# A change to a kernel

A Trainium2 kernel in raw Bass. Each change is traced through the code before it is run; then its result is given, and at the end why.

## The inputs

From the reference program:

~~~python
D_MODEL = 1024
BATCH = 1
SEQ = 512
DEPTH = 1
N_BRANCH = 4
BR_WIDTH = 512
CONV_K = 4
NORM_EPS = 1e-6
GDN_HEADS = 4
GDN_DK = 128
GDN_DV = 128
GDN_CHUNK = 64
GLA_HEADS = 4
GLA_DK = 64
GLA_DV = 128
GLA_LOWRANK = 16
GLA_GATE_NORMALIZER = 16.0
GLA_CHUNK = 64
SSD_HEADS = 8
SSD_HEADDIM = 64
SSD_STATE = 128
SSD_GROUPS = 2
SSD_CHUNK = 64
NSA_HEADS = 8
NSA_KV_HEADS = 2
NSA_HEADDIM = 64
CMP_BLOCK = 32
CMP_STRIDE = 16
SEL_BLOCK = 64
SEL_TOPK = 16
WINDOW = 512
NSA_QBLOCK = 64
FORCED_SCORE = 1e4
GDN_QK = GDN_HEADS * GDN_DK
GDN_V = GDN_HEADS * GDN_DV
GLA_K = GLA_HEADS * GLA_DK
GLA_V = GLA_HEADS * GLA_DV
SSD_INNER = SSD_HEADS * SSD_HEADDIM
SSD_BC = SSD_GROUPS * SSD_STATE
NSA_Q = NSA_HEADS * NSA_HEADDIM
NSA_KV = NSA_KV_HEADS * NSA_HEADDIM
D_IN = sum(w for _, w in IN_SPLITS)
F32 = jnp.float32
_first_inputs = first_inputs
_narrow_inputs = first_inputs
N_MEM = 256
ATTN_HEADS = 8
ATTN_HEAD_DIM = D_MODEL // 16
RET_HEADS = 4
RET_QK_DIM = D_MODEL // 16
def setup_inputs(seed=0):
    out = dict(first_inputs(seed))
    for name, value in second_inputs(seed + 1).items():
        if name != "x":
            out[name + "_2"] = value
    return out
def setup_inputs(seed=0):
    import zlib
    import numpy as np
    out = dict(_drawn_inputs(seed))
    spreads = {}
    factors = {'mem_2': 6.192,
     'norm_mix_w_2': 8.0,
     'attn_q_norm_w_2': 8.0,
     'attn_k_norm_w_2': 8.0,
     'ret_decay_f_2': 47.648,
     'ret_decay_b_2': 47.968,
     'ret_gn_w_2': 8.0,
     'norm_mem_w_2': 8.0,
     'norm_memkv_w_2': 8.0,
     'w_mq_2': 7.453,
     'w_mkv_2': 5.737,
     'mem_q_norm_w_2': 8.0,
     'mem_k_norm_w_2': 8.0,
     'w_mo_2': 5.932,
     'norm_moe_w_2': 8.0,
     'w_group_2': 3.023,
     'w_router_2': 2.929,
     'w_exp_gate_2': 2.768}
    for name, (base, spread) in spreads.items():
        noise = np.random.default_rng([zlib.crc32(name.encode()), seed]).standard_normal(out[name].shape)
        drawn = base * np.exp(spread * noise) if base else spread * noise
        out[name] = jnp.asarray(drawn.astype(out[name].dtype))
    for name, factor in factors.items():
        out[name] = (out[name] * factor).astype(out[name].dtype)
    return out
~~~

## The kernel

This version passes the check below. Parts that the changes do not touch are left out, as marked.

~~~python
import itertools
import math
from contextlib import ExitStack
import numpy as np
import concourse.bass as bass
from concourse import mybir
F32 = mybir.dt.float32
F32R = mybir.dt.float32r
I32 = mybir.dt.int32
U32 = mybir.dt.uint32
ALU = mybir.AluOpType
ACT = mybir.ActivationFunctionType
AX = mybir.AxisListType
P = 128
# ... lines 15 to 17 left out
NT = SEQ // P
# ... lines 19 to 37 left out
N_EXPERTS = 32
N_GROUPS = 4
FF = 512
SLOTS = 64
# ... lines 42 to 108 left out
    def up(self, by=1):
        self.n += by
        return self.sem, by
    def at(self, k):
        return self.sem, self.base + k
    def now(self):
        return self.sem, self.n
class Core:
# ... lines 117 to 140 left out
    def sb(self, stack, name, shape, dt=F32):
        self.uid += 1
        return stack.enter_context(self.nc.sbuf_tensor(f"{name}_{self.uid}", shape, dt))
    def ps(self, stack, name, shape=(P, SEQ), dt=F32):
        self.uid += 1
        return stack.enter_context(self.nc.psum_tensor(f"{name}_{self.uid}", list(shape), dt))
# ... lines 147 to 159 left out
def sum_of(nc, out, pairs):
    for n, (lhsT, rhs) in enumerate(pairs):
        last = nc.tensor.matmul(out, lhsT, rhs, start=(n == 0), stop=(n == len(pairs) - 1))
    return last
# ... lines 164 to 168 left out
def placed(core, name, offset, shape, dt=F32):
    core.uid += 1
    return core.nc.alloc_sbuf_tensor_at(f"{name}_{core.uid}", shape, dt, offset=core.work + offset)
class Dense:
    SLOTS, HIGHS, WIDTH = 3, 2, 3072
    def __init__(self, core, stack, units):
        self.core, self.units = core, units
        self.at = {name: n for n, (name, _) in enumerate(units)}
        self.ring = core.sb(stack, "unit_ring", [P, self.SLOTS, self.WIDTH])
        self.low = core.nc.alloc_sbuf_tensor_at("unit_low", [P, self.SLOTS, self.WIDTH], F32R,
                                                offset=core.nc.sbuf_base - self.SLOTS * self.WIDTH * 4)
        self.high = core.sb(stack, "unit_high", [P, self.HIGHS, self.WIDTH], F32R)
        self.tails = [core.nc.sbuf_base - (self.HIGHS - i) * self.WIDTH * 4 + 8 * KB for i in range(-self.SLOTS, self.HIGHS)]
        self.bank = [core.ps(stack, f"dense{b}") for b in range(2)]
# ... lines 183 to 188 left out
    def tail(self, i, name, shape, offset=0):
# ... lines 190 to 209 left out
        _, k, c = self.units[n][1][part]
# ... lines 211 to 227 left out
        now, self.pieces_left = self.pieces_left[:count], self.pieces_left[count:]
# ... lines 229 to 253 left out
    def fill(self, emit, after=None):
# ... lines 255 to 264 left out
    def channels(self, n, part, col, src, kd=KD, ntok=SEQ, after=None, chunks=None):
# ... lines 266 to 281 left out
    def channels_by_half(self, n, part, col, src, kd=KD, after=None, chunks=None):
# ... lines 283 to 369 left out
        _, token, b = bank_fill
        @self.core.section.vector
        def _(dve):
            dve.wait_ge(*token)
            read(dve, self.bank[b]).then_inc(*self.core.vfree.up())
# ... lines 375 to 377 left out
        _, token, b = bank_fill
        @self.core.section.scalar
        def _(act):
            act.wait_ge(*token)
            read(act, self.bank[b]).then_inc(*self.core.afree.up())
# ... lines 383 to 412 left out
        _, token, b = got
# ... lines 414 to 441 left out
        S.chunk[name, c] = S.temp_free[b] = activated.now()
# ... lines 443 to 455 left out
def dense_z(core, ring, S, name, z, temps, halves=False):
# ... lines 457 to 485 left out
    S.z_ready = core.vfree.now()
# ... lines 487 to 489 left out
    S.zT_ready = {}
# ... lines 491 to 514 left out
def dense_merge(core, ring, S, n, merged, temps, halves=False):
    nc = core.nc
    gated, added = core.sig("gate_tanh"), core.sig("branch_added")
    for i in range(4):
        unit = ring.at[f"merge{n}_{i}"]
        for c in range(2):
# ... lines 521 to 524 left out
            t, part = temps[:, gb], temps[:, 2 + gb]
# ... lines 526 to 545 left out
            if n:
                product, before = core.vfree.now(), S.pool_chunk.get(chunk)
                @core.section.gpsimd
                def _(pool):
# ... lines 550 to 552 left out
                    nc.gpsimd.tensor_tensor(merged[:, chunk, :], merged[:, chunk, :], part, ALU.add).then_inc(*added.up())
# ... lines 554 to 557 left out
    S.yT_free = ring.filled.now()
# ... lines 559 to 561 left out
    S.gate_held = {}
# ... lines 563 to 579 left out
def last_merge(core, ring, S, merged, held, temps):
# ... lines 581 to 583 left out
    S.held_free = held_free
    def gate(chunk):
        unit = ring.at[f"merge3_gate{chunk // 2}"]
        _, token, b = ring.channels(unit, 0, chunk % 2 * P, S.hT)
        ring.round(3)
        at = b if chunk < 6 else None
        t, before = (temps[:, b], S.temp_free[b]) if chunk < 6 else (held[:, chunk - 4, :], held_free[chunk - 4])
        @core.section.scalar
        def _(act):
            act.wait_ge(*token)
            if before:
                act.wait_ge(*before)
            nc.scalar.activation(t, ring.bank[b][:], ACT.Tanh, scale=0.5).then_inc(*gated.up())
        ring.free[b] = gated.now()
        waiting[chunk] = t, gated.now(), at
        S.last_gate = token
        if chunk % 2:
            ring.finish(unit)
    def product(chunk):
        i = max(0, chunk // 2 - 1)
        unit = ring.at[f"merge3_branch{i}"]
        last = chunk in (3, 5, 7)
        _, token, b = ring.channels(unit, 0, (chunk if chunk < 4 else chunk % 2) * P, S.yT, kd=4, after=S.yT_ready)
# ... lines 607 to 609 left out
        part, part_free = temps[:, 2 + b], S.temp_free[2 + b]
        @core.section.vector
        def _(dve):
# ... lines 613 to 616 left out
            nc.vector.scalar_tensor_tensor(out=part, in0=t, scalar=1.0, in1=ring.bank[b][:], op0=ALU.add, op1=ALU.mult).then_inc(*core.vfree.up())
# ... lines 618 to 620 left out
        before = S.pool_chunk[chunk]
        @core.section.gpsimd
        def _(pool):
            pool.wait_ge(*taken)
            pool.wait_ge(*before)
            nc.gpsimd.tensor_tensor(merged[:, chunk, :], merged[:, chunk, :], part, ALU.add).then_inc(*added.up())
# ... lines 627 to 633 left out
    S.yT_free = ring.filled.now()
# ... lines 635 to 647 left out
def gdn_core(core, S, dec, y, qT, kT, vT, k, v, attnT, place, scratch):
    nc, ins, c = core.nc, core.ins, S.banks
    H, B = 4, 64
# ... lines 651 to 657 stand in the diff
    flat = [(qT[:, h, :], ("gdn_q%d" % (h // 2), h % 2)) for h in range(H)] + [(kT[:, h, :], ("gdn_k%d" % (h // 2), h % 2)) for h in range(H)]
    squared, summed = [], []
    def sum_squares(g):
        @section.tensor
        def _(pe):
            pe.wait_ge(*squared[g])
            S.take(pe, g % 2)
            nc.tensor.matmul(c[g % 2][:], core.ones, sq[:, g % 2, :], start=True, stop=True).then_inc(*products.up())
# ... lines 666 to 726 left out
            def _(act):
                act.wait_ge(*turned)
                nc.scalar.copy(dst, src).then_inc(*scalars.up())
# ... lines 730 to 732 left out
            def _(dve):
                dve.wait_ge(*turned)
                nc.vector.tensor_copy(dst, src).then_inc(*vectors.up())
# ... lines 736 to 749 left out
    def _(sp):
        at, _ = core.const_at["level0"]
        masks = ins["shape_constants"][:, at:at + 6 * P].rearrange("p (l n) -> p l n", n=P)
        for s in halves:
            sp.dma_start(level[s], masks[s, :, s]).then_inc(*core.dma.up(16))
            sp.dma_start(one_b[s], core.const("ident")[s, s]).then_inc(*core.dma.up(16))
    levels_landed = core.dma.now()
    scored, decayed = {}, {}
    def scores(t):
        rows, kk, qk = c[t % 2], c[2 + t % 2], c[4 + t % 2]
        tile = slice(t * P, (t + 1) * P)
        @section.tensor
        def _(pe):
            S.take(pe, t % 2, 2 + t % 2, 4 + t % 2)
            if t == 0:
# ... lines 765 to 771 stand in the diff
                last = nc.tensor.matmul(qk[:, h * P:(h + 1) * P], kT[:, h, tile], qT[:, h, tile], start=True, stop=True)
            last.then_inc(*products.up())
        got = products.now()
        dl, da, dq = (decays[t % 2][:, i, :] for i in range(3))
        before = decayed.get(t - 2)
        @section.vector
        def _(dve):
# ... lines 779 to 785 left out
            r, l, a = four(rows[:]), four(dl), four(da)
            link(nc.vector.tensor_tensor(l, strict[:].unsqueeze(1).to_broadcast([P, H, P]), r, ALU.subtract))
            link(nc.vector.tensor_tensor(a, causal[:].unsqueeze(1).to_broadcast([P, H, P]), r, ALU.add))
            link(nc.vector.tensor_tensor(l, l, hb(cum, t), ALU.add))
            nc.vector.tensor_tensor(a, a, hb(cum, t), ALU.subtract).then_inc(*vectors.up())
        spread = vectors.now()
        @section.scalar
        def _(act):
# ... lines 794 to 798 left out
            nc.scalar.activation(dq, rows[:], ACT.Exp).then_inc(*scalars.up())
# ... lines 800 to 802 left out
        def _(pool):
            q, l = qT[:, :, tile], four(dl)
            pool.wait_ge(*exped)
            nc.gpsimd.tensor_tensor(l, l, hb(beta, t), ALU.mult).then_inc(*pools.up())
# ... lines 807 to 810 left out
        dl, da, _ = (decays[t % 2][:, i, :] for i in range(3))
# ... lines 812 to 893 left out
    def update(j):
        lvl, t = jobs[j]
        @section.vector
        def _(dve):
            if lvl == 0:
# ... lines 899 to 902 left out
                nc.vector.tensor_tensor(invT_b[:, t], ones, first[j % 2], ALU.subtract).then_inc(*vectors.up())
# ... lines 904 to 906 left out
            if lvl < LEVELS - 1:
                nc.vector.tensor_tensor(invT_b[:, t], invT_b[:, t], second[j % 2], ALU.subtract)
                nc.vector.tensor_tensor(inv_b[:, t], inv_b[:, t], third[j % 2], ALU.subtract).then_inc(*vectors.up())
# ... lines 910 to 913 left out
            nc.vector.tensor_tensor(inv_b[s, t], inv_b[s, t], third[j % 2][s], ALU.subtract).then_inc(*vectors.up())
# ... lines 915 to 941 left out
        def _(dve):
            dve.wait_ge(*twice[j])
            nc.vector.memset(four(invT[:, t, :])[halves[1], :, halves[0]], 0.0)
            nc.vector.tensor_scalar(four(invT[:, t, :])[0:B, :, B:P], second[j % 2][0:B], -1.0, None, ALU.mult).then_inc(*vectors.up())
# ... lines 946 to 1006 left out
        def _(act):
            act.wait_ge(*solved[t])
            nc.scalar.copy(u[:, t, :], c[t % 2][:])
            nc.scalar.copy(wT[:, t, :], c[2 + t % 2][:]).then_inc(*scalars.up())
# ... lines 1011 to 1015 left out
    def _(dve):
        nc.vector.memset(state[:], 0.0).then_inc(*vectors.up())
# ... lines 1018 to 1029 left out
        read = products.now()
        @section.vector
        def _(dve):
            dve.wait_ge(*read)
            nc.vector.tensor_tensor(new[:, t % 2, :], u[:, t, :], c[4][:], ALU.subtract).then_inc(*vectors.up())
# ... lines 1035 to 1058 left out
        def _(act):
            act.wait_ge(*stepped)
            nc.scalar.copy(y[:, t, :], c[t % 2][:]).then_inc(*scalars.up())
# ... lines 1062 to 1064 left out
    S.core_done = [products.now(), vectors.now(), scalars.now(), pools.now()]
# ... lines 1066 to 1068 left out
    before = S.reduced.get(t - 2)
    @core.section.scalar
    def _(act):
        act.wait_ge(*S.y_tile[t])
        if before:
            act.wait_ge(*before)
        nc.scalar.activation(sq, y[:, t, :], ACT.Square).then_inc(*scalars.up())
    squared = scalars.now()
    @core.section.vector
    def _(dve):
        dve.wait_ge(*squared)
        nc.vector.tensor_reduce(S.head_sums[:, t * 4:(t + 1) * 4], sq.rearrange("p (h w) -> p h w", h=4), AX.X, ALU.add
                                ).then_inc(*vectors.up())
    S.reduced[t] = vectors.now()
def finish_branch(core, S, y, z, place, gain, heads, eps, banks, ahead=False):
    nc, c = core.nc, S.banks
    section = core.section
# ... lines 1086 to 1107 left out
        S.z_free = vectors.now()
# ... lines 1109 to 1115 left out
    def _(act):
        act.wait_ge(*summed)
        f = 1.0 if heads == 1 else 4.0
        nc.scalar.activation(sums, sums, ACT.Sqrt, scale=f / width, bias=eps[:, 0:1]).then_inc(*scalars.up())
    rooted = scalars.now()
    @section.vector
    def _(dve):
        dve.wait_ge(*rooted)
        nc.vector.reciprocal(sums, sums).then_inc(*vectors.up())
# ... lines 1125 to 1174 left out
        def _(dve):
            dve.wait_ge(*high)
            nc.vector.tensor_tensor(yT[:, 1, :, tile], src, yT[:, 0, :, tile], ALU.subtract).then_inc(*vectors.up())
        S.bank_free[b] = vectors.now()
# ... lines 1179 to 1185 left out
    section = core.section
# ... lines 1187 to 1198 left out
        def _(dve):
            dve.wait_ge(*got)
            nc.vector.tensor_tensor(gk[:, t, :], c[b][:, 0:256], b_gk[:], ALU.add).then_inc(*vectors.up())
        S.bank_free[b] = vectors.now()
# ... lines 1203 to 1205 left out
    def _(act):
        link = linker(act, core.achain)
        act.wait_ge(*added)
        link(nc.scalar.activation(mag[:], gk[:], ACT.Abs))
        nc.scalar.activation(mag[:], mag[:], ACT.Exp, scale=-1.0).then_inc(*scalars.up())
# ... lines 1211 to 1213 left out
    def _(act):
        act.wait_ge(*exped)
        nc.scalar.activation(mag[:], mag[:], ACT.Ln, bias=core.one[:, 0:1]).then_inc(*scalars.up())
    logged = scalars.now()
    @section.vector
    def _(dve):
        link = linker(dve, core.vchain)
        dve.wait_ge(*logged)
        link(nc.vector.scalar_tensor_tensor(out=gk[:], in0=gk[:], scalar=0.0, in1=mag[:], op0=ALU.min, op1=ALU.subtract))
        nc.vector.tensor_scalar(gk[:], gk[:], 1.0 / 16.0, None, ALU.mult).then_inc(*vectors.up())
    S.gk_ready = vectors.now()
    yield
def gla_core(core, S, y, qk, v, gk, place):
    nc, c = core.nc, S.banks
    H, DK, DV = 4, 64, 128
    section = core.section
# ... lines 1230 to 1235 left out
    dec = place("state_decay", 92 * KB + 3584 + 2048, [DK, NT * H])
# ... lines 1237 to 1241 left out
    def _(sp):
        for token in S.core_done:
            sp.wait_ge(*token)
        for i, name in enumerate(names):
            sp.dma_start(mats[:, i, :], core.const(name)).then_inc(*core.dma.up(16))
    landed = core.dma.now()
    @section.vector
    def _(dve):
        for token in S.core_done:
            dve.wait_ge(*token)
        nc.vector.memset(state[:], 0.0).then_inc(*vectors.up())
# ... lines 1253 to 1264 left out
    def _(act):
        for token in S.core_done:
            act.wait_ge(*token)
        act.wait_ge(*summed)
        nc.scalar.activation(dec[:], c[0][0:DK, 0:NT * H], ACT.Exp).then_inc(*scalars.up())
    S.bank_free[0] = decayed = scalars.now()
# ... lines 1271 to 1293 left out
        S.bank_free[0] = S.bank_free[1] = S.bank_free[2] = scalars.now()
# ... lines 1295 to 1318 left out
                def _(act):
                    act.wait_ge(*got)
                    nc.scalar.copy(facT[:, n, :], c[b][0:DK, :]).then_inc(*scalars.up())
# ... lines 1322 to 1324 left out
                def _(dve):
                    dve.wait_ge(*got)
                    nc.vector.tensor_copy(facT[:, n, :], c[b][0:DK, :]).then_inc(*vectors.up())
# ... lines 1328 to 1387 left out
        S.bank_free[2] = S.y_tile[t] = scalars.now()
# ... lines 1389 to 1391 left out
    S.core_done = [products.now(), vectors.now(), scalars.now()]
def ssd_core(core, S, dec, skip, y, x, Bt, bT, cT, place):
    nc, c = core.nc, S.banks
    H, HD = 8, 64
    section = core.section
    products, vectors, scalars = (core.sig(f"core_{n}") for n in ("products", "vectors", "scalars"))
    pools = core.sig("core_pools")
    decay = [place("decay", (72 + 4 * i) * KB, [P, H, P]) for i in range(2)]
    xdt = [place("x_dt", (80 + 2 * i) * KB, [P, SEQ]) for i in range(2)]
# ... lines 1401 to 1407 stand in the diff
    @section.vector
    def _(dve):
        for token in before:
            dve.wait_ge(*token)
        nc.vector.memset(state[:], 0.0).then_inc(*vectors.up())
    moved = vectors.now()
    stepped, weighed, ended = {}, {}, {}
    def scores(t):
        tile = slice(t * P, (t + 1) * P)
        @section.tensor
        def _(pe):
            S.take(pe, 0, 1, 2)
# ... lines 1420 to 1427 stand in the diff
        got = products.now()
        d = decay[t % 2]
        @section.vector
        def _(dve):
# ... lines 1432 to 1435 left out
            for half in range(2):
                link(nc.vector.tensor_tensor(d[:, 4 * half:4 * half + 4, :], c[half][:].rearrange("p (h c) -> p h c", h=4),
                                             causal[:].unsqueeze(1).to_broadcast([P, 4, P]), ALU.add))
            nc.vector.tensor_tensor(d[:], d[:], hb(cum, t, P), ALU.subtract).then_inc(*vectors.up())
        spread = S.bank_free[0] = S.bank_free[1] = vectors.now()
        @section.scalar
        def _(act):
            act.wait_ge(*spread)
            nc.scalar.activation(d[:], d[:], ACT.Exp).then_inc(*scalars.up())
        exped = scalars.now()
        @section.gpsimd
        def _(pool):
# ... lines 1448 to 1455 left out
            nc.gpsimd.tensor_tensor(per(xend[t % 2][:]), per(xdt[t % 2][:]), hb(e_rest, t, HD), ALU.mult).then_inc(*pools.up())
# ... lines 1457 to 1464 left out
        S.bank_free[2] = weighed[t] = vectors.now()
    def outputs(t, moved):
# ... lines 1467 to 1492 left out
        def _(dve):
# ... lines 1494 to 1504 left out
            nc.vector.tensor_tensor(y[:, t, :], y[:, t, :], part[:], ALU.add).then_inc(*vectors.up())
            S.moved = moving
        S.bank_free[3] = S.bank_free[4] = S.bank_free[5] = collected[t] = S.y_tile[t] = vectors.now()
# ... lines 1508 to 1517 left out
    S.core_done = [products.now(), vectors.now(), scalars.now(), pools.now()]
def dense_gla(core, ring, S, qk, v, names, halves=False):
# ... lines 1520 to 1538 left out
    nc, bank = core.nc, S.banks[5]
# ... lines 1540 to 1549 left out
    def _(act):
        act.wait_ge(*turned)
        nc.scalar.copy(dst, bank[:].rearrange("p (t n) -> p t n", t=NT)).then_inc(*scalars.up())
    S.bank_free[5] = scalars.now()
    return turned, scalars.now()
def dense_ssd_x(core, ring, S, x, xT, taps, bias, temps):
    def turn(chunk):
        name, c = f"ssd_x{chunk // 2}", chunk % 2
        S.conv_out_free[("ssd_x1", "ssd_b")[chunk // 2], c], S.ssd_x_ready = turn_chunk(
            core, S, xT[:, c, :], S.chunk[name, c], x[:, :, chunk * P:(chunk + 1) * P])
    chunk = 0
    for i in range(2):
        for _ in dense_conv(core, ring, S, f"ssd_x{i}", taps, bias, 2 * i, lambda c: xT[:, c, :], temps, False):
# ... lines 1563 to 1566 left out
    S.turn_last_x = lambda: turn(3)
def dense_ssd_bc(core, ring, S, Bt, bT, cT, taps, bias, temps):
    def turn(g):
        _, S.ssd_ready = turn_chunk(core, S, bT[:, g, :], S.chunk["ssd_b", g], Bt[:, :, g * P:(g + 1) * P])
    for c, _ in enumerate(dense_conv(core, ring, S, "ssd_b", taps, bias, 4, lambda c: bT[:, c, :], temps, False)):
# ... lines 1572 to 1575 left out
    for _ in dense_conv(core, ring, S, "ssd_c", taps, bias, 6, lambda c: cT[:, c, :], temps, False):
        yield
    turn(1)
    S.ssd_conv_ready = S.chunk["ssd_c", 1]
# ... lines 1580 to 1607 left out
        S.cmp_ready = ring.by_scalar(got, read)
# ... lines 1609 to 1615 left out
        S.nsa_keys_ready = ring.by_vector(got, lambda dve, bank: nc.vector.tensor_copy(kT[:], bank[:]))
# ... lines 1617 to 1627 left out
        S.nsa_values_ready = ring.by_vector(got, lambda dve, bank: nc.vector.tensor_copy(
            v[:], bank[:].rearrange("p (t g d) -> p t g d", t=NT, g=2)))
# ... lines 1630 to 1632 left out
    section = core.section
# ... lines 1634 to 1658 left out
    def _(act):
        act.wait_ge(*got)
        nc.scalar.copy(pb[:], c[0][0:HD, 0:2]).then_inc(*scalars.up())
    S.bank_free[0] = biased = scalars.now()
# ... lines 1663 to 1680 left out
    S.bank_free[1] = ready = scalars.now()
# ... lines 1682 to 1693 left out
    def _(dve):
        dve.wait_ge(*got)
        nc.vector.tensor_copy(kcmpT[:, 0:N_CMP], c[2][:, 0:N_CMP])
        nc.vector.tensor_copy(vcmp[0:N_CMP], c[3][0:N_CMP, 0:P].rearrange("p (g d) -> p g d", g=2)).then_inc(*vectors.up())
    S.bank_free[2] = S.bank_free[3] = S.compressed = vectors.now()
    yield
def nsa_attention(core, S, z, gates, qT, ksT, kwT, vs, vw, kcmpT, vcmp, place):
    nc, c = core.nc, S.banks
    HD = 64
    section = core.section
# ... lines 1704 to 1802 left out
    def turn(j, pe):
# ... lines 1804 to 1816 left out
    def keep(j, act):
        for f, heads in enumerate(fills[j], first_fill[j]):
# ... lines 1819 to 1821 left out
            cols, rows = len(heads) * chunks[j] * P, min(P, jobs[j]["n"])
            nc.scalar.copy(prT[0:rows, f % 4, 0:cols], t_bank[f % 2][0:rows, 0:cols]).then_inc(*turned.up())
            keep_token[f] = turned.now()
    def mix(j, pe):
# ... lines 1826 to 1834 left out
        for k in range(count):
            for i, half in enumerate(halves):
                f, at = place_of(j, i)
                rows, v = jobs[j]["v"][i][k]
# ... lines 1839 to 1851 left out
    for j in range(n + 3):
        if j < n and j % 12 == 0 and 2 <= j // 12 + 1 < 4 and j:
            tables(j // 12 + 1)
        @section.tensor
# ... lines 1856 to 1865 stand in the diff
                if j < n:
                    maximum(j, i, dve)
            if 1 <= j < n + 1:
# ... lines 1869 to 1880 left out
    S.bank_free[2] = S.bank_free[3] = turned.now()
    S.bank_free[4], S.bank_free[5] = gate_token[2], gate_token[3]
    S.gated = gate_token
    S.z_free = gated.now()
    S.core_done = [scored.now(), maxed.now(), exped.now(), scaled.now(), transposed.now(), turned.now(), mixed.now(), gated.now()]
def sparse_channels(core, S, y):
    nc, section = core.nc, core.section
    vectors, scalars = core.sig("core_vectors"), core.sig("core_scalars")
    for h in range(4):
        @section.scalar
        def _(act):
            act.wait_ge(*S.gated[h])
            act.wait_ge(*S.yT_free)
            nc.scalar.copy(S.yT[:, 0, h, :], y[:, h, :]).then_inc(*scalars.up())
        high = scalars.now()
        @section.vector
        def _(dve):
            dve.wait_ge(*high)
            nc.vector.tensor_tensor(S.yT[:, 1, h, :], y[:, h, :], S.yT[:, 0, h, :], ALU.subtract).then_inc(*vectors.up())
    S.yT_ready = vectors.now()
def small_chain(core, ring, S, w_small, w_pair, smallT, small, gkT, head_par, dec, temp):
    nc, c = core.nc, S.banks
    section = core.section
    products, vectors, scalars = (core.sig(f"core_{n}") for n in ("products", "vectors", "scalars"))
    rate, dt, cum, e_cum, e_rest, e_total, beta, gates = (dec[n] for n in ("rate", "dt", "cum", "e_cum", "e_rest", "e_total", "beta", "gates"))
    @section.scalar
    def _(act):
        act.wait_ge(*S.small_landed)
        nc.scalar.copy(w_pair[:, 0], w_small[:]).then_inc(*scalars.up())
    rounded = scalars.now()
    @section.vector
    def _(dve):
        dve.wait_ge(*rounded)
        nc.vector.tensor_tensor(w_pair[:, 1], w_small[:], w_pair[:, 0], ALU.subtract).then_inc(*vectors.up())
# ... lines 1915 to 1926 left out
    S.gkT_ready = here = ring.by_vector(got, read)
# ... lines 1928 to 1944 left out
    S.bank_free[5] = shifted = vectors.now()
# ... lines 1946 to 1958 left out
    def _(act):
        act.wait_ge(*exped)
        nc.scalar.activation(e[:], e[:], ACT.Ln, bias=core.one[:, 0:1]).then_inc(*scalars.up())
    logged = scalars.now()
    @section.vector
    def _(dve):
        link = linker(dve, core.vchain)
        dve.wait_ge(*logged)
        nc.vector.tensor_scalar(beta[:], beta[:], 0.5, 0.5, ALU.mult, ALU.add)
        nc.vector.tensor_scalar(gates[:], gates[:], 0.5, 0.5, ALU.mult, ALU.add)
        link(nc.vector.scalar_tensor_tensor(out=dt[:], in0=x[:], scalar=0.0, in1=e[:], op0=ALU.max, op1=ALU.add))
# ... lines 1970 to 1982 stand in the diff
    @section.vector
    def _(dve):
# ... lines 1985 to 1990 stand in the diff
    def _(act):
        act.wait_ge(*spread)
        nc.scalar.activation(e_rest[:], e_rest[:], ACT.Exp)
        nc.scalar.activation(e_cum[:], cum[:], ACT.Exp)
        nc.scalar.activation(flat(e_total), c[4][:, n:2 * n], ACT.Exp).then_inc(*scalars.up())
    S.bank_free[4] = S.decays_ready = scalars.now()
    yield
def first_norm(core, ring, S, x, gain, hT, place):
    nc = core.nc
    section = core.section
# ... lines 2001 to 2007 left out
        def _(act):
            act.wait_ge(*S.x_landed[t])
            nc.scalar.activation(junk[t][:], x[:, t, :], ACT.Square, accum_out=rs[:, t:t + 1]).then_inc(*scalars.up())
# ... lines 2011 to 2013 left out
        def _(dve):
            dve.wait_ge(*S.x_landed[t])
            nc.vector.tensor_tensor_reduce(junk[t][:], x[:, t, :], x[:, t, :], 1.0, 0.0, ALU.mult, ALU.add, rs[:, t:t + 1]
                                           ).then_inc(*vectors.up())
# ... lines 2018 to 2028 left out
        def _(dve):
            dve.wait_ge(*rooted[t])
            nc.vector.reciprocal(rs[:, t:t + 1], rs[:, t:t + 1]).then_inc(*vectors.up())
# ... lines 2032 to 2034 left out
        def _(dve):
            dve.wait_ge(*inverted[t])
            nc.vector.tensor_scalar(x[:, t, :], x[:, t, :], rs[:, t:t + 1], None, ALU.mult).then_inc(*vectors.up())
# ... lines 2038 to 2040 left out
        def _(act):
            act.wait_ge(*inverted[t])
            nc.scalar.mul(x[:, t, :], x[:, t, :], rs[:, t:t + 1]).then_inc(*scalars.up())
        scaled[t] = scalars.now()
    @section.scalar
    def _(act):
        nc.scalar.preload_act_table_set(SQRT)
# ... lines 2048 to 2074 left out
    S.x_free = products.now()
    yield
    def keep_chunk(k):
# ... lines 2078 to 2085 left out
        def _(dve):
            dve.wait_ge(*high)
            nc.vector.scalar_tensor_tensor(out=hT[:, 1, k, :], in0=banks[k][:], scalar=gain[:, k:k + 1], in1=hT[:, 0, k, :],
                                           op0=ALU.mult, op1=ALU.subtract).then_inc(*vectors.up())
        S.first_chunks[k] = vectors.now()
# ... lines 2091 to 2097 left out
    S.hT_ready = vectors.now()
def split_merged(core, S, merged, k):
    nc, section, hT = core.nc, core.section, S.hT
    vectors, scalars = core.sig("core_vectors"), core.sig("core_scalars")
    @section.scalar
    def _(act):
        if k == 0:
            act.wait_ge(*S.last_gate)
        act.wait_ge(*S.merged_chunk[k])
        nc.scalar.mul(hT[:, 0, k, :], merged[:, k, :], 0.5).then_inc(*scalars.up())
    high = scalars.now()
    @section.vector
    def _(dve):
        dve.wait_ge(*high)
        nc.vector.scalar_tensor_tensor(out=hT[:, 1, k, :], in0=merged[:, k, :], scalar=0.5, in1=hT[:, 0, k, :],
                                       op0=ALU.mult, op1=ALU.subtract).then_inc(*vectors.up())
    S.split[k] = vectors.now()
def output_projection(core, ring, S, x, xin, gain_row, w_high, w_low, temps, turn_memory, mem_keys, load_mix_gain):
    nc = core.nc
    section = core.section
# ... lines 2118 to 2122 left out
    part = S.out_part
# ... lines 2124 to 2126 left out
    def _(sp):
        sp.wait_ge(*split[KD - 1])
        for t in range(NT):
            sp.dma_start(x[:, t, :], xin[:, t, :]).then_inc(*S.x_sems[t].up(16))
# ... lines 2131 to 2152 left out
    def residual(t):
# ... lines 2154 to 2164 left out
        def _(dve):
            dve.wait_ge(*squared)
            nc.vector.tensor_tensor(sums[:, 0:1], sums[:, 0:1], sums[:, 1:2], ALU.add).then_inc(*vectors.up())
        summed = vectors.now()
        @section.scalar
        def _(act):
            act.wait_ge(*summed)
            nc.scalar.activation(sums[:, 0:1], sums[:, 0:1], ACT.Sqrt, scale=1.0 / D, bias=core.eps[:, 0:1]).then_inc(*scalars.up())
# ... lines 2173 to 2192 left out
        def _(dve):
            dve.wait_ge(*again[t])
            nc.vector.tensor_tensor(x[:, t, :], x[:, t, :], part[:], ALU.add).then_inc(*vectors.up())
# ... lines 2196 to 2199 left out
    def turn(t):
        turned[t] = turn_rows(core, S, S.normed_rows[:, t % 2, :], ready[t], hT, slice(t * P, (t + 1) * P), (2 * (t % 2), 2 * (t % 2) + 1),
                              [done[t, 1]])
# ... lines 2203 to 2212 left out
    S.w_out_done = [done[3, 1], vectors.now()]
    next(mem_keys)
    turn(2)
    next(mem_keys)
    turn(3)
    next(mem_keys)
    S.hT_ready = turned[3][1]
    S.temp_free = [scalars.now()] * 4
def blocks(core, x, xin, route, route_landed):
    nc, ins = core.nc, core.ins
# ... lines 2223 to 2230 stand in the diff
    S.causal = core.sb(st, "causal", [P, P])
    head_gain = {n: core.sb(st, n, [P, w]) for n, w in (("onorm_b", P), ("onorm_c", SEQ))}
    assert nc.sbuf_base >= core.route_end
    S.head_sums = core.sb(st, "head_sums", [P, 22])
    S.hT = hT = core.sb(st, "hT", [P, 2, KD, SEQ], F32R)
    ring = Dense(core, st, dense_units(ins) + dense_units_two(ins))
    S.banks = [core.ps(st, f"core{b}") for b in range(6)]
    temps = core.sb(st, "dense_temps", [P, 4, SEQ])
    core.sb(st, "block_one_work", [P, WORK // 4])
    core.work = nc.sbuf_base - WORK
    experts = ExpertRing(core, nc.sbuf_base)
    place = lambda name, offset, shape, dt=F32: placed(core, name, offset, shape, dt)
    def scratch(name, offset, shape):
        core.uid += 1
        return nc.alloc_sbuf_tensor_at(f"{name}_{core.uid}", shape, F32, offset=core.x_at + offset)
# ... lines 2246 to 2248 left out
    S.yT = place("yT", 36 * KB, [P, 2, 4, SEQ], F32R)
    S.y_tile = {}
# ... lines 2251 to 2256 left out
    S.x_sems = [core.sig(f"x_tile{t}_landed") for t in range(NT)]
    constants = core.sig("constants_ready")
    with core.block() as section:
        core.section = section
# ... lines 2261 to 2263 left out
            def _(sp):
                for dst, src in pairs:
                    sp.dma_start(dst, src).then_inc(*landed.up(16))
# ... lines 2267 to 2273 left out
        S.constants_ready = constants.now()
        S.ident_landed = load("ident", (core.ident, core.const("ident")))
        @section.sync
        def _(sp):
            for t in range(NT):
                sp.dma_start(x[:, t, :], xin[:, t, :]).then_inc(*S.x_sems[t].up(16))
        S.x_landed = [s.now() for s in S.x_sems]
        ring.load()
        S.gain_landed = load("first_gain", (first_gain[:], ins["norm_pre"]))
        S.sums_landed = load("sum_constants", (core.ones, core.const("ones")), (core.upto, core.const("upto")), (small_of["conv_a"][:], ins["conv_a"]))
        ring.load()
        S.small_landed = load("small_weights", *[(w_small[:, :, a:a + n], w_in[:, :, AT[i]:AT[i] + n]) for a, n, i in (
            (0, 16, "gla_gk"), (16, 8, "gdn_beta"), (24, 8, "ssd_dt"), (32, 24, "nsa_gate"))],
                              *[(head_par[:, a:a + n], ins[i].to_broadcast([P, n])) for a, n, i in (
            (0, 4, "a_log_a"), (4, 8, "a_log_c"), (12, 4, "dt_bias_a"), (16, 8, "dt_bias_c"))])
# ... lines 2289 to 2303 left out
        def _(dve):
            dve.wait_ge(*S.sums_landed)
# ... lines 2306 to 2315 left out
        for i in range(8):
            next(inputs)
            if i == 0:
                wait_for(section.tensor, [S.sums_landed])
# ... lines 2320 to 2437 left out
        def _(sp):
            for i in range(4):
                sp.dma_start(w_raw[:, 2 * i:2 * i + 2, :], w_out[:, 2 * i:2 * i + 2, :]).then_inc(*S.x_sems[i].up(16))
# ... lines 2441 to 2459 left out
            def _(act):
                act.wait_ge(*w_landed[k // 2])
                nc.scalar.copy(w_high(k)[:, cols], w_raw[:, k, cols]).then_inc(*ring.rounded.up())
# ... lines 2463 to 2465 left out
                def _(dve):
                    dve.wait_ge(*rounded)
                    nc.vector.tensor_tensor(w_low[:, k, cols], w_raw[:, k, cols], w_high(k)[:, cols], ALU.subtract).then_inc(*rest_by_vector.up())
# ... lines 2469 to 2471 left out
                def _(pool):
                    pool.wait_ge(*rounded)
                    nc.gpsimd.tensor_tensor(w_low[:, k, cols], w_raw[:, k, cols], w_high(k)[:, cols], ALU.subtract).then_inc(*ring.split.up())
# ... lines 2475 to 2503 left out
    def _(eng):
        for token in tokens:
            eng.wait_ge(*token)
# ... lines 2507 to 2572 left out
        def _(dve):
            dve.wait_ge(*high)
            nc.vector.tensor_tensor(dst[:, 1, ks, tile], src, dst[:, 0, ks, tile], ALU.subtract).then_inc(*vectors.up())
# ... lines 2576 to 2591 left out
    def _(act):
        act.wait_ge(*ready)
        act.wait_ge(*free)
        nc.scalar.copy(dst[:, 0, k, :], bank[:]).then_inc(*high_done.up())
    high = high_done.now()
    @section.vector
    def _(dve):
        dve.wait_ge(*high)
        nc.vector.tensor_tensor(dst[:, 1, k, :], bank[:], dst[:, 0, k, :], ALU.subtract).then_inc(*low_done.up())
# ... lines 2601 to 2667 left out
class TurnedRows:
# ... lines 2669 to 2671 left out
    def __getitem__(self, at):
        _, part, k, cols = at
# ... lines 2674 to 2722 left out
    def _(dve):
        dve.wait_ge(*summed)
        nc.vector.tensor_scalar(terms[:], sums[:], EPS / D, EPS * EPS, ALU.mult, ALU.add).then_inc(*vectors.up())
# ... lines 2726 to 2749 left out
        def _(pe):
            pe.wait_ge(*squared[g])
            S.take(pe, g % 2)
            sum_of(nc, c[g % 2][:, 0:width], [(ones, sq[g % 2][:, i, 0:width]) for i in range(len(groups[g]))]).then_inc(*products.up())
        summed.append(products.now())
        @section.scalar
        def _(act):
            act.wait_ge(*summed[g])
            nc.scalar.copy(inv[:, g, 0:width], c[g % 2][:, 0:width]).then_inc(*scalars.up())
# ... lines 2759 to 2812 left out
    def _(dve):
        link = linker(dve, core.vchain)
        dve.wait_ge(*logged)
        link(nc.vector.scalar_tensor_tensor(out=lg[:], in0=lg[:], scalar=0.0, in1=mag[:], op0=ALU.min, op1=ALU.subtract))
# ... lines 2817 to 2826 left out
        def _(act):
            act.wait_ge(*spread)
            nc.scalar.activation(decays[h][:], decays[h][:], ACT.Exp).then_inc(*scalars.up())
# ... lines 2830 to 2972 left out
def mixer_attention(core, S, qT, kT, v, tables, sc, pr, prT, neg, sums, inv):
# ... lines 2974 to 3035 left out
    def turn(j, pe):
# ... lines 3037 to 3075 left out
    for j in range(n + 4):
        if j < n and j % 4 == 0 and 1 <= j // 4 < 3:
            fetch(j // 4 + 1)
        @section.tensor
# ... lines 3080 to 3089 stand in the diff
                if j < n:
                    maximum(j, i, dve)
            if 1 <= j < n + 1:
# ... lines 3093 to 3154 left out
def memory_attention(core, S, qT, kT, roots, pr, prT, neg, sums, inv, top):
# ... lines 3156 to 3161 left out
    def scores(j, pe):
# ... lines 3163 to 3168 left out
        sum_of(nc, c[j % 2][:, 0:N_MEM], [(qT[:, 2 * h + i, t * P:(t + 1) * P], kT[:, 2 * h + i, :]) for i in range(2)]).then_inc(*scored.up())
# ... lines 3170 to 3195 left out
    def turn(j, pe):
# ... lines 3197 to 3242 left out
def block_two(core, ring, S, x, place, load, temps, mem_keys, memT, kT_mem, route, route_landed, experts):
# ... lines 3244 to 3325 left out
    def _(sp):
        load_route_weights(core, route, route_landed, sp)
    rows = TurnedRows(place)
    turn = lambda i, done: turn_unit(core, S, x, rows, mem_gain, gain_landed, i, done)
# ... lines 3330 to 3343 left out
    def _(act):
        nc.scalar.preload_act_table_set(LOG_AND_EXP)
# ... lines 3346 to 3376 left out
    def _(sp):
        for n, token in enumerate((values_done, values_done, S.mem_scored, S.mem_scored, S.mem_jobs_turned)):
            sp.wait_ge(*token)
            experts.load(sp, n)
    memory_output(core, ring, S, x, [S.chunk["turned", k] for k in range(KD)], route, route_landed, experts.x_parts)
    experts.logits = S.banks[0]
def memory_output(core, ring, S, x, chunks, route, route_landed, x_parts):
# ... lines 3384 to 3399 left out
    def turn(i, f):
# ... lines 3401 to 3481 left out
    def _(act):
        act.wait_ge(*summed_of[2])
        nc.scalar.copy(partial[0:36, :], sums_bank[0:36, :]).then_inc(*kept.up())
# ... lines 3485 to 3502 left out
def expert_layout():
# ... lines 3504 to 3519 left out
    upto = [{e: reader[:n + 1].count(e) for e in "av"} for n in range(len(order))]
# ... lines 3521 to 3528 left out
ROUTE_CONSTANTS = ("group_slots", "below", "expert_first", "expert_halves", "group_ids", "minus_row")
class ExpertRing:
    SLOTS = 7
# ... lines 3532 to 3545 left out
    def item(self, n):
        p, i = n // 6, n % 6
        kind = ("gate", "up", "gate", "up", "down", "down")[i]
        part = i % 2 if kind == "down" else i // 2
        width = D if kind == "down" else FF
        rows = 2 * P if kind == "down" else 4 * P
# ... lines 3552 to 3560 left out
    def load_half(self, sp, n, half):
# ... lines 3562 to 3564 left out
        rows = slice(half * k, (half + 1) * k)
# ... lines 3566 to 3568 left out
def moe(core, x, gain, part_gain, route, route_landed, experts):
    nc, ins = core.nc, core.ins
    st = ExitStack()
    sb = lambda n, s, dt=F32: core.sb(st, n, s, dt)
    E, S = N_EXPERTS, SLOTS
    PAIRS, GROUPS, RING = E // 2, E // 8, experts.SLOTS
    ITEMS = 6 * PAIRS
    order, place, reader, upto = expert_layout()
# ... lines 3577 to 3599 left out
    cnt, more, over = sb("cnt", [E, 1]), sb("more", [E, 8]), sb("over", [E, 1])
# ... lines 3601 to 3623 left out
    def wait_read(eng, job):
        n = place[job]
        eng.wait_ge(*(side_a if reader[n] == "a" else side_v).at(upto[n][reader[n]]))
# ... lines 3627 to 3647 left out
    def rank_tokens(pe):
# ... lines 3649 to 3655 left out
        nc.tensor.matmul(side[2][:, 3 * E:NT * E], ones_r, both_r[:, 0:E], start=False, stop=True).then_inc(*ranked.up())
# ... lines 3657 to 3687 left out
    def expand(pe, p, i, halves=(0, 1)):
        n, g, q, part = 6 * p + i, p // 4, p % 4, i // 2
        bank = up_bank if i % 2 else gate_bank
        view, _ = item(n)
        for half in halves:
            if i % 2 == 0:
                wait_read(pe, ("gather", g, 4 * part + 2 * half + 1))
# ... lines 3695 to 3727 left out
    def scatter(pe, p, i):
# ... lines 3729 to 3734 left out
        rows = pickT[:, p % 2, t * P:(t + 1) * P]
        cols = slice(h * SEQ, (h + 1) * SEQ)
        nc.tensor.matmul(side_bank(job)[:], rows, y_hi[:, cols], start=True, stop=False)
        nc.tensor.matmul(side_bank(job)[:], rows, y_lo[:, cols], start=False, stop=True).then_inc(*filled.up())
    def account_sums(pe, step):
# ... lines 3740 to 3742 left out
        if step == 1:
            last = sum_of(nc, bank[0:E, 0:1], [(picked2[:, c, t * E:(t + 1) * E], core.ones[:, 0:1]) for c in range(2) for t in range(NT)])
        elif step == 2:
            pe.wait_ge(*counted.at(1))
            nc.tensor.matmul(bank[:, 0:E], over[:, 0:1].to_broadcast([E, P]), route["below"][0:E, 0:E], start=True, stop=True)
            last = nc.tensor.matmul(bank[0:E, E:E + 1], core.upto[0:E, 0:E], over[:], start=True, stop=True)
        else:
            pe.wait_ge(*based.at(1))
            nc.tensor.matmul(bank[0:1, 0:N_OVER], core.ones[0:E, 0:1], ended[:], start=True, stop=True)
            last = nc.tensor.matmul(bank[0:1, N_OVER:N_OVER + 1], core.ones[0:E, 0:1], over[:], start=True, stop=True)
        last.then_inc(*filled.up())
# ... lines 3754 to 3782 left out
    def choose_experts(dve, link):
# ... lines 3784 to 3809 left out
        nc.vector.tensor_reduce(rs[:], route["sums"][:].rearrange("p (t i) -> p t i", t=NT), AX.X, ALU.add).then_inc(*totalled.up())
# ... lines 3811 to 3847 left out
    def gate_tokens(dve, link):
# ... lines 3849 to 3853 left out
        nc.vector.tensor_tensor(gates[:], gates[:], rs[:].unsqueeze(1).to_broadcast([P, 2, NT]), ALU.mult).then_inc(*gates_s.up())
# ... lines 3855 to 3875 left out
    def rest_of_rows(dve, p, h):
# ... lines 3877 to 3880 left out
        nc.vector.tensor_tensor(y_lo[:, cols], row_bank[h][:], y_hi[:, cols], ALU.subtract).then_inc(*split.up())
# ... lines 3882 to 3888 left out
    def account(dve, link, step):
# ... lines 3890 to 3892 left out
        if step == 1:
            nc.vector.tensor_scalar(cnt[:], bank[0:E, 0:1], float(S - CAP), None, ALU.add).then_inc(*side_v.up())
            wait_read(dve, job)
            link(nc.vector.tensor_scalar(more[:], group_slots[0:E, 1:9], float(S), cnt[:, 0:1], ALU.mult, ALU.is_lt))
            nc.vector.tensor_reduce(over[:], more[:], AX.X, ALU.add).then_inc(*counted.up())
        elif step == 2:
            link(nc.vector.tensor_copy(incl[:], bank[0:E, E:E + 1]))
            nc.vector.tensor_scalar(ended[:], group_slots[0:E, 0:N_OVER], incl[:, 0:1], None, ALU.is_ge).then_inc(*based.up())
# ... lines 3901 to 3940 left out
    def spill_products(pe, o):
# ... lines 3942 to 3978 left out
        for i in range(2 * NT):
# ... lines 3980 to 3982 left out
            rows = pickT[:, 0, t * P:(t + 1) * P]
# ... lines 3984 to 4027 left out
    with core.block() as block:
# ... lines 4029 to 4103 left out
        def _(act):
            act.wait_ge(*route_landed.now())
            nc.scalar.copy(ones_r, core.ones).then_inc(*constants_r.up())
            nc.scalar.copy(below_r, route["below"][:]).then_inc(*constants_r.up())
            nc.scalar.copy(halves_r, route["expert_halves"][:]).then_inc(*constants_r.up())
# ... lines 4109 to 4192 left out
    st.close()
def build_program(nc, ins, out):
    core = Core(nc, ins, out)
    core.const_at = CONST_AT
    top = ExitStack()
# ... lines 4198 to 4203 stand in the diff
    x = core.sb(top, "x", [P, NT, D])
    core.x_at = nc.sbuf_base - NT * D * 4
    start = at = nc.sbuf_base
    def late(name, shape):
        nonlocal at
        out = nc.alloc_sbuf_tensor_at(name, shape, F32, offset=at)
        at += -(-4 * math.prod(shape[1:]) // 32) * 32
        return out
    route = {n: late(f"route_{n}", [P, CONST_AT[n][1]]) for n in ROUTE_CONSTANTS}
    route["w"], gains = late("w_route", [P, KD, 36]), late("moe_gains", [P, 2, KD])
    route["gains"], route["sums"] = gains, late("route_sums", [P, 4 * NT])
    core.route_end = at
    route_landed = core.sig("route_weights_landed")
    experts = blocks(core, x, ins["x"][0].rearrange("(t p) d -> p t d", p=P), route, route_landed)
    core.sb(top, "route_space", [P, (at - start) // 4])
    moe(core, x, gains[:, 0, :], gains[:, 1, :], route, route_landed, experts)
CONST_AT, CONSTANTS = shape_constants()
# ... lines 4221 to 4258 left out
~~~

## The check

Each version is built for the chip and then run in the instruction-level simulator with its race detector on. The run must end, and the outputs must be finite and agree with the reference within bounds. A version can fail by a data race, a semaphore race, a deadlock, NaN or inf, wrong values, a read of memory that it has not written, or a refusal by the build. The simulator fills memory that was never written with NaN and refuses most reads of bytes that still belong to an earlier tile.

## Change 1, to the kernel above

~~~diff
--- before.py
+++ after.py
@@ -651,7 +651,7 @@
     halves = (slice(0, B), slice(B, P))
     section = core.section
     products, vectors, scalars, pools = (core.sig(f"core_{n}") for n in ("products", "vectors", "scalars", "pools"))
-    cum, e_cum, e_rest, e_total, rate, beta = (dec[n] for n in ("cum", "e_cum", "e_rest", "e_total", "rate", "beta"))
+    cum, e_cum, e_rest, e_total, beta = (dec[n] for n in ("cum", "e_cum", "e_rest", "e_total", "beta"))
     four = lambda ap: ap.rearrange("p (h c) -> p h c", h=H)
     hb = lambda ap, t: ap[:, t, 0:H].unsqueeze(2).to_broadcast([P, H, P])
     sq, inv = place("squares", 0, [P, 2, SEQ]), scratch("norms", 0, [P, 8, SEQ])
@@ -765,7 +765,8 @@
                 pe.wait_ge(*normed[-1])
                 pe.wait_ge(*S.decays_ready)
             for h in range(H):
-                nc.tensor.matmul(rows[:, h * P:(h + 1) * P], rate[:, t, h:h + 1].to_broadcast([P, P]), core.upto, start=True, stop=True)
+                sum_of(nc, rows[:, h * P:(h + 1) * P], [(dec[part][:, t, h:h + 1].to_broadcast([P, P]), core.upto_rounded[:])
+                                                        for part in ("rate_high", "rate_low")])
             for h in range(H):
                 nc.tensor.matmul(kk[:, h * P:(h + 1) * P], kT[:, h, tile], kT[:, h, tile], start=True, stop=True)
             for h in range(H):
@@ -1401,7 +1402,7 @@
     xend = [place("x_end", (84 + 2 * i) * KB, [P, SEQ]) for i in range(2)]
     state, part = place("state", 92 * KB, [P, SEQ]), place("part", 94 * KB, [P, SEQ])
     causal = S.causal
-    cum, e_cum, e_rest, e_total, rate, dt = (dec[k] for k in ("cum", "e_cum", "e_rest", "e_total", "rate", "dt"))
+    cum, e_cum, e_rest, e_total, dt = (dec[k] for k in ("cum", "e_cum", "e_rest", "e_total", "dt"))
     hb = lambda ap, t, w: ap[:, t, 4:12].unsqueeze(2).to_broadcast([P, H, w])
     per = lambda ap: ap.rearrange("p (h c) -> p h c", h=H)
     before = S.core_done
@@ -1420,8 +1421,8 @@
             if t == 0:
                 pe.wait_ge(*S.ssd_ready)
             for h in range(H):
-                nc.tensor.matmul(c[h // 4][:, (h % 4) * P:(h % 4 + 1) * P], rate[:, t, 4 + h:5 + h].to_broadcast([P, P]), core.upto,
-                                 start=True, stop=True)
+                sum_of(nc, c[h // 4][:, (h % 4) * P:(h % 4 + 1) * P], [(dec[part][:, t, 4 + h:5 + h].to_broadcast([P, P]), core.upto_rounded[:])
+                                                                       for part in ("rate_high", "rate_low")])
             for g in range(2):
                 last = nc.tensor.matmul(c[2][:, g * P:(g + 1) * P], bT[:, g, tile], cT[:, g, tile], start=True, stop=True)
             last.then_inc(*products.up())
@@ -1856,10 +1857,10 @@
         def _(pe):
             if j < n:
                 scores(j, pe)
+            if 2 <= j < n + 2:
+                turn(j - 2, pe)
             if 3 <= j < n + 3:
                 mix(j - 3, pe)
-            if 2 <= j < n + 2:
-                turn(j - 2, pe)
         @section.vector
         def _(dve):
             for i in range(2):
@@ -1970,13 +1971,20 @@
         link(nc.vector.tensor_tensor(rate[:], dt[:], a[:].unsqueeze(1).to_broadcast([P, NT, 12]), ALU.mult))
         nc.vector.tensor_scalar(rate[:], rate[:], -1.0, None, ALU.mult).then_inc(*vectors.up())
     rated = vectors.now()
+    @section.scalar
+    def _(act):
+        act.wait_ge(*S.sums_landed)
+        nc.scalar.copy(core.upto_rounded[:], core.upto)
+        act.wait_ge(*rated)
+        nc.scalar.copy(dec["rate_high"][:], rate[:]).then_inc(*scalars.up())
+    rate_rounded = scalars.now()
     yield
     n = NT * 12
     flat = lambda ap: ap[:].rearrange("p t h -> p (t h)")
     @section.tensor
     def _(pe):
         S.take(pe, 4)
-        pe.wait_ge(*rated)
+        pe.wait_ge(*rate_rounded)
         nc.tensor.matmul(c[4][:, 0:n], core.upto, flat(rate), start=True, stop=True)
         nc.tensor.matmul(c[4][:, n:2 * n], core.ones, flat(rate), start=True, stop=True).then_inc(*products.up())
     summed = products.now()
@@ -1985,6 +1993,8 @@
         link = linker(dve, core.vchain)
         dve.wait_ge(*summed)
         link(nc.vector.tensor_copy(flat(cum), c[4][:, 0:n]))
+        dve.wait_ge(*rate_rounded)
+        nc.vector.tensor_tensor(dec["rate_low"][:], rate[:], dec["rate_high"][:], ALU.subtract)
         nc.vector.tensor_tensor(flat(e_rest), c[4][:, n:2 * n], flat(cum), ALU.subtract).then_inc(*vectors.up())
     spread = vectors.now()
     @section.scalar
@@ -2223,8 +2233,11 @@
     st = ExitStack()
     S = Progress()
     w_in = ins["w_in"][0].rearrange("(k p) n -> p k n", p=P)
+    rate_at = nc.sbuf_base
     dec = {n: core.sb(st, n, [P, NT, w]) for n, w in (("rate", 12), ("dt", 12), ("cum", 12), ("e_cum", 12),
                                                       ("e_rest", 12), ("e_total", 12), ("beta", 4), ("gates", 24))}
+    dec["rate_high"] = core.sb(st, "rate_high", [P, NT, 12], F32R)
+    dec["rate_low"] = nc.alloc_sbuf_tensor_at("rate_low", [P, NT, 12], F32R, offset=rate_at)
     small_of = {n: core.sb(st, n, s) for n, s in (
         ("conv_a", [P, 12, 4]), ("conv_c", [P, 8, 4]), ("conv_bias_c", [P, 8]), ("d_skip_c", [P, 8]))}
     head_par = core.sb(st, "head_parameters", [P, 24])
@@ -3080,10 +3093,10 @@
         def _(pe):
             if j < n:
                 scores(j, pe)
+            if 3 <= j < n + 3:
+                turn(j - 3, pe)
             if 4 <= j < n + 4:
                 mix(j - 4, pe)
-            if 3 <= j < n + 3:
-                turn(j - 3, pe)
         @section.vector
         def _(dve):
             for i in range(2):
@@ -4198,6 +4211,7 @@
     ident = core.sb(top, "ident", [P, P])
     ones = core.sb(top, "ones", [P, P])
     upto_m = core.sb(top, "upto", [P, P])
+    core.upto_rounded = nc.alloc_sbuf_tensor_at("upto_rounded", [P, P], F32R, offset=nc.sbuf_base - 4 * P)
     few = core.sb(top, "few", [P, 4])
     core.ident, core.ones, core.upto, core.eps, core.eps4, core.gn_eps, core.one = (
         ident[:], ones[:], upto_m[:]) + tuple(few[:, i:i + 1] for i in range(4))
~~~

### Trace

1. The hunks in order:
   - gdn_core drops the name `rate`. Its row matmuls become two F32R matmuls per head over `dec["rate_high"]`, `dec["rate_low"]` and `core.upto_rounded`, in bank `c[t % 2]`.
   - ssd_core does the same in banks `c[0]`, `c[1]`.
   - nsa_attention puts `turn(j - 2)` before `mix(j - 3)` on the tensor queue.
   - small_chain adds a scalar block with two copies, one `scalars` increment and token `rate_rounded`. The tensor wait changes from `rated` to it, and the vector block gains a wait and a subtract.
   - blocks adds `rate_high` (4 x 12 x 4 = 192 bytes per partition) and `rate_low` at `rate_at`.
   - The mixer puts `turn(j - 3)` before `mix(j - 4)`.
   - build_program adds `upto_rounded` at `nc.sbuf_base - 4 * P`.

2. Where does `upto_rounded` lie? `upto_m` is [P, 128] fp32, 512 bytes per partition, and was allocated just before. `sbuf_base - 512` is therefore its first byte, and the F32R view covers exactly `upto`. `few` is allocated afterwards and is not touched.

3. Who writes it? `nc.scalar.copy(core.upto_rounded[:], core.upto)` reads and writes the same bytes, element on element. It runs after `act.wait_ge(*S.sums_landed)`, the token of the load that includes `core.upto`. The name's values are those of the `upto` constant, a 0/1 selection judging by its use as a prefix sum; rounding leaves 0 and 1 unchanged. Later fp32 readers, such as the `core.upto[0:E, 0:E]` matmul in moe, then see the same values.

4. Can a reader of `upto` run during that write? The cumulative matmul waits on `rate_rounded`, which is incremented by the copy after the upto copy. ScalarE's queue is strict FIFO by the Trainium skill's TensorE page, and the increment belongs to the later engine instruction. A vector block before the input loop waits on `S.sums_landed`; the lines after that wait are left out and might read `upto`. If they do, that read is earlier on the vector queue than the work behind `logged`: the scalar Ln waits on `exped`, downstream of `S.bank_free[5] = shifted = vectors.now()`. The new copy follows that Ln on the scalar queue. This ordering comes from tokens, not only from a landed load.

5. Where does `rate_low` lie? `rate_at = nc.sbuf_base` is taken immediately before the comprehension whose first entry is `("rate", 12)`. If the base is already aligned, `rate_low` has exactly rate's 192 bytes. The preceding sizes are x at 16384, the three matrices at 512 each and `few` at 16 bytes. `late` rounds to 32 and starts from `nc.sbuf_base`, which fits a base that is at a multiple of 32 there. The alias is thus byte for byte.

6. Life of `rate` by hand. Vector writes it in place and increments to `rated`. Scalar waits on `rated` and writes `rate_high`. Tensor waits on `rate_rounded`, which implies `rated`, and reads `flat(rate)` twice, with the second matmul incrementing to `summed`. Vector waits on `summed` and on `rate_rounded`, then executes `rate_low = rate - rate_high` over the old bytes. Both fp32 matmuls are finished, since matmuls complete in program order, and the scalar read is finished by the second wait. No WAR gap remains. Input and output addresses coincide exactly, so even a vector mode that splits the pattern would not shift elements.

7. Does anything still need the original `rate`? The printed users were the two core functions, and both lost the name. small_chain's last reads are the two matmuls and the subtract. e_rest uses `c[4]` and `cum`, and e_cum uses `cum`. The `link` on the cum copy is retained before the new wait, so e_rest still reads a linked `cum`.

8. Is `rate_low` complete when scores(0) reads it? The subtract has no increment, but e_rest directly behind it on the strictly ordered vector queue has one. Scalar waits on `spread` and increments to `S.decays_ready`, and gdn scores at t = 0 has `pe.wait_ge(*S.decays_ready)`. At t = 1 and t = 3 the bytes are constant. ssd reads the same small buffers later on that same tensor queue, if gdn precedes it; its printed `before = S.core_done` supports that order.

9. PSUM bits: for h = 0, start=True writes columns 0:128 and start=False adds to them. For h = 1, start=True clears the bank's bits, but h = 0 has already had both terms. The last, h = 3, ends at column 512, exactly one bank. In ssd, h = 4 moves to `c[1]`. No partial sum is open when bits are cleared.

10. Operand legality: both operands are F32R and both come from engine writes to F32R tensors (scalar copy, vector subtract). The [P,1] stationary broadcast to [P,P] has step 0 as before. The Trainium skill does not say anything against it for float32r. Output is fp32, with 128 columns.

11. Precision: high plus the rounded residual carries nearly the full fp32 mantissa, multiplied by 0 or 1 and added in fp32. `cum` still comes from fp32 matmuls, so row minus column differs only by a tiny amount before Exp. The bounds should hold.

12. Could the new scalar wait on `rated` make a cycle? The vector block giving `rated` waits on `logged`, whose scalar Ln is earlier on the queue. Every new wait names a token created earlier in the code. `core_scalars` gains one increment by `up()`, so later tokens shift with it and the scalar queue alone raises it.

13. nsa reorder: does turn wait for something that now follows it? Take j = 3: scores(3), turn(1), mix(0). turn(1) needs scaled rows of job 1 and transpose banks freed by `keep`. Fills use `t_bank[f % 2]` and `prT[..., f % 4, ...]`. With two fills for each job's two halves, turn(1) would have fills 2, 3 and need keeps 0, 1, which need no mix. In a middle trip j = 7, with two fills for each job, turn(5) would have fills 10, 11 and need keeps 8, 9, which need slots of fills 4, 5, mixed for job 2 at trip 5. The last trip has only mix(n - 1). The wait lines in `turn` and `mix` are left out, but this geometry leaves no dependence on the moved mix. With fewer fills per job, four prT slots reach back still further in jobs: fill f's turn needs keep f - 2, then mix f - 6.

14. Do the swapped parts share a bank or counter? The end lines give banks 2, 3 to `turned` and 4, 5 to gate tokens, with separate `transposed` and `mixed` counters. Their order across banks therefore carries no accumulation state.

15. Mixer: at j = 4, turn(1) then mix(0); at j = n + 2, turn(n - 1) then mix(n - 2); at j = n + 3, mix(n - 1) alone. The waits are left out. turn(j - 3) can only name keep tokens already made in earlier trips, and those keeps can only name mixes of earlier trips, all ahead on the tensor queue. No cycle can be built from tokens of that form.

16. Space: growth is 192 bytes, and the total cannot be formed because WORK is not printed. `assert nc.sbuf_base >= core.route_end` only gains slack. Work and tails are relative to the moved base, and 192 is a multiple of 32.

17. Weighing: no fault follows from the printed lines. The riskiest new access is the in-place write of `rate_low` over `rate`, closed by `dve.wait_ge(*summed)` with `dve.wait_ge(*rate_rounded)`. What remains is small: unseen waits in the swapped attention parts, and the builder's view of the aliased F32R tensors. A pass is forecast.

Verdict before the run: it passes the check (chance of passing: 84 in 100).

### Result

The version read memory that it had not written, or went out of bounds.

~~~text
RuntimeError: Attempt to read data for sbuf tensor upto_3 (id: 8) accessed memory that's potentially conflicting with
  - upto_rounded_49 (line 4214, 
~~~

## Trying a fix

The message, cut after "line 4214,", reports a read through `upto_3` of bytes that conflict with `upto_rounded_49`; line 4214 is the new allocation at `nc.sbuf_base - 4 * P`. Its 128 x 4 = 512 bytes are exactly `upto`. In small_chain, `nc.scalar.copy(core.upto_rounded[:], core.upto)` makes those bytes belong to the F32R tensor. The cumulative matmul waits for `rate_rounded`, after that copy, and still reads `core.upto`; it is likely the refused read. moe's `core.upto[0:E, 0:E]` would follow. Equal values do not restore ownership. Both tensors stay live, so the rounded one needs bytes of its own. Reordering small_chain alone would leave moe. `rate_low` over `rate` is different: no printed read of `rate` follows the subtract. The new tensor goes after the `route_end` assert, outside the route tensors.

~~~diff
--- before.py
+++ after.py
@@ -2245,4 +2245,5 @@
     head_gain = {n: core.sb(st, n, [P, w]) for n, w in (("onorm_b", P), ("onorm_c", SEQ))}
     assert nc.sbuf_base >= core.route_end
+    core.upto_rounded = core.sb(st, "upto_rounded", [P, P], F32R)
     S.head_sums = core.sb(st, "head_sums", [P, 22])
     S.hT = hT = core.sb(st, "hT", [P, 2, KD, SEQ], F32R)
@@ -4212,5 +4213,4 @@
     ones = core.sb(top, "ones", [P, P])
     upto_m = core.sb(top, "upto", [P, P])
-    core.upto_rounded = nc.alloc_sbuf_tensor_at("upto_rounded", [P, P], F32R, offset=nc.sbuf_base - 4 * P)
     few = core.sb(top, "few", [P, 4])
     core.ident, core.ones, core.upto, core.eps, core.eps4, core.gn_eps, core.one = (
~~~

No write through `upto_rounded` touches `upto` any more, so every fp32 reader keeps its tensor, while gdn and ssd read the separate rounded copy behind `S.decays_ready`. The main risk is space: 512 more bytes per partition in blocks, with WORK and other allocations unseen. Later bases move by a multiple of 32. Hidden waits around the swapped attention parts and the `rate_low` alias remain smaller risks. A pass is more likely than not. Chance of passing: 66 in 100.

The patched version was refused by the build.

~~~text
AssertionError: ran out of SBUF while allocating tensor block_one_work_37 (dt.float32[128, 25600]); need 102400B, have 101888B (base=127456, top=229344)
  line 4271, in kernel: build_program(nc, ins, out)
  line 4231, in build_program: experts = blocks(core, x, ins["x"][0].rearrange("(t p) d -> p t d", p=P), route, route_landed)
  line 2253, in blocks: core.sb(st, "block_one_work", [P, WORK // 4])
  line 143, in sb: return stack.enter_context(self.nc.sbuf_tensor(f"{name}_{self.uid}", shape, dt))
~~~

### A second try, on top of the first

The first cause still stands, untested; the patch fell short on space. `block_one_work_37` needs 102400 bytes and 229344 - 127456 leaves 101888, a shortage of 512: exactly the added tensor. Without it the block ends exactly at the top, so no separate copy fits in that layout. The alias therefore has to be lent in turns. `unit_ring` and `unit_low` already alternate over shared bytes this way. The cumulative matmul must finish before the rounding copy. After the last row matmuls of gdn, a copy through `core.upto` must give the bytes back, before likely left-out readers. ssd must take them again after `S.core_done` and return them for moe. Scalar performs all four copies; product tokens guard both returns, `spread` and `before` both takes.

~~~diff
--- before.py
+++ after.py
@@ -774,4 +774,9 @@
             last.then_inc(*products.up())
         got = products.now()
+        if t == NT - 1:
+            @section.scalar
+            def _(act):
+                act.wait_ge(*got)
+                nc.scalar.copy(core.upto, core.upto_rounded[:]).then_inc(*scalars.up())
         dl, da, dq = (decays[t % 2][:, i, :] for i in range(3))
         before = decayed.get(t - 2)
@@ -1413,4 +1418,10 @@
         nc.vector.memset(state[:], 0.0).then_inc(*vectors.up())
     moved = vectors.now()
+    @section.scalar
+    def _(act):
+        for token in before:
+            act.wait_ge(*token)
+        nc.scalar.copy(core.upto_rounded[:], core.upto).then_inc(*scalars.up())
+    upto_ready = scalars.now()
     stepped, weighed, ended = {}, {}, {}
     def scores(t):
@@ -1421,4 +1432,5 @@
             if t == 0:
                 pe.wait_ge(*S.ssd_ready)
+                pe.wait_ge(*upto_ready)
             for h in range(H):
                 sum_of(nc, c[h // 4][:, (h % 4) * P:(h % 4 + 1) * P], [(dec[part][:, t, 4 + h:5 + h].to_broadcast([P, P]), core.upto_rounded[:])
@@ -1428,4 +1440,9 @@
             last.then_inc(*products.up())
         got = products.now()
+        if t == NT - 1:
+            @section.scalar
+            def _(act):
+                act.wait_ge(*got)
+                nc.scalar.copy(core.upto, core.upto_rounded[:]).then_inc(*scalars.up())
         d = decay[t % 2]
         @section.vector
@@ -1974,6 +1991,4 @@
     @section.scalar
     def _(act):
-        act.wait_ge(*S.sums_landed)
-        nc.scalar.copy(core.upto_rounded[:], core.upto)
         act.wait_ge(*rated)
         nc.scalar.copy(dec["rate_high"][:], rate[:]).then_inc(*scalars.up())
@@ -2001,4 +2016,5 @@
     def _(act):
         act.wait_ge(*spread)
+        nc.scalar.copy(core.upto_rounded[:], core.upto)
         nc.scalar.activation(e_rest[:], e_rest[:], ACT.Exp)
         nc.scalar.activation(e_cum[:], cum[:], ACT.Exp)
@@ -2245,5 +2261,4 @@
     head_gain = {n: core.sb(st, n, [P, w]) for n, w in (("onorm_b", P), ("onorm_c", SEQ))}
     assert nc.sbuf_base >= core.route_end
-    core.upto_rounded = core.sb(st, "upto_rounded", [P, P], F32R)
     S.head_sums = core.sb(st, "head_sums", [P, 22])
     S.hT = hT = core.sb(st, "hT", [P, 2, KD, SEQ], F32R)
@@ -4213,4 +4228,5 @@
     ones = core.sb(top, "ones", [P, P])
     upto_m = core.sb(top, "upto", [P, P])
+    core.upto_rounded = nc.alloc_sbuf_tensor_at("upto_rounded", [P, P], F32R, offset=nc.sbuf_base - 4 * P)
     few = core.sb(top, "few", [P, 4])
     core.ident, core.ones, core.upto, core.eps, core.eps4, core.gn_eps, core.one = (
~~~

The layout returns to one that was allocated before. Each fp32 reader printed sees `upto` after it owns the bytes, and both row matmul groups see the rounded view behind a scalar token. Three scalar increments are new; `up()` shifts later tokens with them. Risks are a left-out `core.upto` read while the bytes are lent, the untested `rate_low` alias, and unseen attention waits. A pass is somewhat likelier than not. Chance of passing: 68 in 100.

The patched version passed the check.

The run confirms that lending the bytes in turns satisfies the check; no hunk was tested alone, and the patched version was not run on a chip. The patch keeps the whole change, but it only satisfies the check: if `upto` holds zeros and ones, each hand-over copy writes back the values that the bytes already held. ScalarE now also holds its queue for all of `before` ahead of the ssd copy. The first try's "so the rounded one needs bytes of its own" is false: the overlay passed. The second try's "The alias therefore has to be lent in turns" is too strong: the shortage rules out a further allocation ahead of `block_one_work`, but the printed lines do not rule out free bytes inside that block. The return in gdn and the take in ssd rest on a guess at left-out readers between them. No printed reader of `core.upto` needs the return except the ssd take itself.

## Why change 1 failed

The deciding rule is read from the message, and the passing run agrees with it: once bytes are written under another tensor, most reads of them under the old one are refused until they are written under that name again. Before the change nothing printed wrote over `upto` under a second name, so its readers needed only the landed load.

A chip keeps no tensor names. The use of `upto` as a prefix sum indicates zeros and ones, which rounding leaves alone, and the waits order the accesses. Only the checker is likely to object; no chip run of the failing version is shown.

The first try met a second limit: "block_one_work" takes all that remains up to the top of SBUF, so any further tensor ahead of it has to find its bytes inside the existing layout.

The trace in hindsight. Step 3 went wrong: "Later fp32 readers, such as the `core.upto[0:E, 0:E]` matmul in moe, then see the same values." It assumed that equal values make a read under the old name acceptable, without testing who owns the bytes. The trace had both halves: step 2 found the exact overlay, and step 4 placed the `core.upto` matmul after the copy. Step 4 then asked only about a race.

Step 7 asked whether anything still needed the original `rate`, but no step listed the readers of `upto` in the same way. The check's refusal of bytes that belong to another tile, though worded for an earlier one, pointed to the rule. Step 17 named "the builder's view of the aliased F32R tensors" and dismissed it as small; the fault was the simulator's refusal of a read. The `rate_low` overlay, traced in step 6, stays in the patched version.

To carry over. When a change writes a second tensor over an existing one's bytes, list every later read under the old name through the end of the kernel; this simulator refuses most such reads, even if they are ordered and the values are equal, unless the bytes have first been written under the old name again.
